# A change to a kernel

A Trainium2 kernel in raw Bass. Each change is traced through the code before it is run; then its result is given, and at the end why.

## The inputs

From the reference program:

~~~python
D_MODEL = 2048
BATCH = 1
SEQ = 256
DEPTH = 1
DEC_BATCH = 8
DEC_SEQ = 4
PAST_LEN = 256
PAGE_SIZE = 128
N_HEADS = 16
HEAD_DIM = 64
D_ATTN = N_HEADS * HEAD_DIM
D_CONV = 1024
CONV_W = 3
D_FF = ((8 * D_MODEL // 3 + 255) // 256) * 256
Q_BLOCK = 128
RMS_EPS = 1e-6
ATTN_SCALE = HEAD_DIM ** -0.5
FORGET_BIAS_INIT = 4.0
IN_SIZES = (D_ATTN, D_ATTN, D_ATTN, N_HEADS, D_CONV, D_CONV, D_CONV, D_MODEL, D_MODEL)
N_IN = sum(IN_SIZES)
kernel_name = "fox_shortconv_gated_hybrid_step"
_drawn_inputs = setup_inputs
def setup_inputs(seed: int = 0) -> dict:
    key = jax.random.key(seed)
    ks = jax.random.split(key, 24)
    n_pages = PAST_LEN // PAGE_SIZE
    n_pool = (DEC_BATCH * n_pages * 5) // 4
    nrm = lambda k, shape, s=1.0: jax.random.normal(k, shape, jnp.float32) * s
    page_table = jax.random.permutation(ks[0], n_pool)[:DEC_BATCH * n_pages]
    page_table = page_table.reshape(DEC_BATCH, n_pages).astype(jnp.int32)
    return {
        "x_prompt": nrm(ks[1], (BATCH, SEQ, D_MODEL)),
        "x_sample": nrm(ks[2], (DEC_BATCH, DEC_SEQ, D_MODEL)),
        "cache_k": nrm(ks[3], (DEPTH, n_pool, PAGE_SIZE, N_HEADS, HEAD_DIM)),
        "cache_v": nrm(ks[4], (DEPTH, n_pool, PAGE_SIZE, N_HEADS, HEAD_DIM)),
        "cache_logf": jax.nn.log_sigmoid(FORGET_BIAS_INIT + nrm(ks[5], (DEPTH, n_pool, PAGE_SIZE, N_HEADS), 0.5)),
        "state_conv": nrm(ks[6], (DEPTH, DEC_BATCH, CONV_W - 1, D_CONV)),
        "page_table": page_table,
        "c_prompt": nrm(ks[7], (BATCH, D_MODEL)),
        "c_sample": nrm(ks[8], (DEC_BATCH, D_MODEL)),
        "w_ada": nrm(ks[9], (DEPTH, D_MODEL, 6 * D_MODEL), 0.5 * D_MODEL ** -0.5),
        "b_ada": nrm(ks[10], (DEPTH, 6 * D_MODEL), 0.02),
        "g_pre1": 1.0 + nrm(ks[11], (DEPTH, D_MODEL), 0.02),
        "w_in": nrm(ks[12], (DEPTH, D_MODEL, N_IN), D_MODEL ** -0.5),
        "b_f": FORGET_BIAS_INIT + nrm(ks[13], (DEPTH, N_HEADS), 0.5),
        "w_conv": nrm(ks[14], (DEPTH, CONV_W, D_CONV), CONV_W ** -0.5),
        "w_oa": nrm(ks[15], (DEPTH, D_ATTN, D_MODEL), D_ATTN ** -0.5),
        "w_ob": nrm(ks[16], (DEPTH, D_CONV, D_MODEL), D_CONV ** -0.5),
        "w_o": nrm(ks[17], (DEPTH, D_MODEL, D_MODEL), D_MODEL ** -0.5),
        "g_post1": 1.0 + nrm(ks[18], (DEPTH, D_MODEL), 0.02),
        "g_pre2": 1.0 + nrm(ks[19], (DEPTH, D_MODEL), 0.02),
        "w_ffn_in": nrm(ks[20], (DEPTH, D_MODEL, 2 * D_FF), D_MODEL ** -0.5),
        "w_ffn_out": nrm(ks[21], (DEPTH, D_FF, D_MODEL), D_FF ** -0.5),
        "g_post2": 1.0 + nrm(ks[22], (DEPTH, D_MODEL), 0.02),
    }
def setup_inputs(seed=0):
    import zlib
    import numpy as np
    out = dict(_drawn_inputs(seed))
    spreads = {}
    factors = {'cache_logf': 8.0, 'g_post1': 8.0, 'g_pre2': 23.221, 'g_post2': 33.091}
    for name, (base, spread) in spreads.items():
        noise = np.random.default_rng([zlib.crc32(name.encode()), seed]).standard_normal(out[name].shape)
        drawn = base * np.exp(spread * noise) if base else spread * noise
        out[name] = __import__('jax').numpy.asarray(drawn.astype(out[name].dtype))
    for name, factor in factors.items():
        out[name] = (out[name] * factor).astype(out[name].dtype)
    return out
~~~

## The kernel

This version passes the check below. Parts that the changes do not touch are left out, as marked.

~~~python
from contextlib import ExitStack, contextmanager
import numpy as np
import concourse.bass as bass
import concourse.mybir as mybir
from concourse.alu_op_type import AluOpType as ALU
F32 = mybir.dt.float32
F32R = mybir.dt.float32r
I32 = mybir.dt.int32
ACT = mybir.ActivationFunctionType
AX = mybir.AxisListType
P = 128
EPS = 1e-6
# ... lines 13 to 18 left out
class Own:
    def __init__(self, eng, sem):
        self.eng, self.sem, self.n, self.turn = eng, sem, 0, 0
    def mark(self, ins):
        ins.then_inc(self.sem, 1)
        self.n += 1
    def step(self):
        self.eng.sem_inc(self.sem, 1)
        self.n += 1
    def wait(self, n=None):
        self.eng.wait_ge(self.sem, (self.n if n is None else n) + self.turn)
# ... lines 30 to 38 left out
def layer(nc, x_prompt, x_sample, cache_k, cache_v, cache_logf, state_conv, page_table, c_prompt,
# ... lines 40 to 42 left out
    _, TP, D = x_prompt.shape
    SB, ST, _ = x_sample.shape
    TS = SB * ST
    NT = TP + TS
    _, POOL, PAGE, H, DH = cache_k.shape
    NPG = page_table.shape[1]
    DA = H * DH
# ... lines 50 to 52 left out
    KT = D // P
# ... lines 54 to 56 left out
    NC = 1 + SB
    NMOD = 6
    SCALE = DH ** -0.5
    PAST = NPG * PAGE
    assert PAGE == P and NPG == 2 and DH == 64 and TP == 2 * P and CW == 3 and KT == 16
# ... lines 62 to 64 left out
    CU = CF + H
# ... lines 66 to 71 left out
    X_DVE = 10
# ... lines 73 to 116 left out
    PIECE = 2
# ... lines 118 to 128 left out
    ROW_BANK = (4, 5, 4, 5, 6, 7, 6, 7, 2, 3, 7, 2)
    KEYS = PAST + TS
    CT = KA // 2
    ctx = ExitStack()
    with ctx:
# ... lines 134 to 136 left out
        at = [base]
        def place(name, shape, dt=F32, where=None):
            size = 4 * int(np.prod(shape[1:]))
            if where is None:
                where = at[0]
                at[0] += -(-size // 32) * 32
            assert where % 32 == 0, name
            return nc.alloc_sbuf_tensor_at(name, shape, dt, offset=where)
        ident = place("ident", [P, P])
# ... lines 146 to 154 left out
        sel = place("sel", [H, KA, 2 * ST])
# ... lines 156 to 158 left out
        cq = place("cq", [H, TS])
        lf = place("lf", [H, NT])
        lfr = place("lfr", [P, 3, H])
        bf = place("bf", [H, 1])
# ... lines 163 to 166 left out
        lfc = place("lfc", [P, SB, NPG, H], where=at[0] - -(-4 * NT // 32) * 32)
# ... lines 168 to 175 left out
        R = at[0]
# ... lines 177 to 195 left out
        st_rows = place("st_rows", [SB * 2, DC], where=off_act + D * 4 + 1024)
        xn = [place(f"xn{j}", [P, SK, NT], where=o_qkv + j * SK * NT * 4) for j in range(2)]
        o = o_qkv
        z_p = place("z_p", [P, KC, CW - 1 + TP], where=o); o += KC * (CW - 1 + TP) * 4
        z_s = place("z_s", [P, KC, SB, CW - 1 + ST], where=o); o += KC * SB * (CW - 1 + ST) * 4
        u_t = place("u_t", [P, MT, NT], where=o); o += MT * NT * 4
        conv = place("conv", [P, MT, NT], where=o); o += MT * NT * 4
        acc_C = place("acc_C", [P, MT, NT], where=o - MT * NT * 4)
        acc_B = place("acc_B", [P, MT, NT], where=tail)
        acc_u1 = place("acc_u1", [P, MT, NT], where=o_qkv + 3 * B_ACT8)
        acc_C1 = place("acc_C1", [P, MT, NT], where=o_qkv + 3 * B_ACT8 + MT * NT * 4)
        acc_half = (u_t, acc_C, acc_B, acc_u1, acc_C1)
        o = o_qkv + 20480
        lfz = place("lfz", [H, NT], where=o); o += NT * 4
        lfe = place("lfe", [H, NT], where=o); o += NT * 4
        st_T = place("st_T", [P, KC, SB, 2], where=o); o += KC * SB * 2 * 4
        wf = place("wf", [P, KT, H], where=o); o += KT * H * 4
        assert o <= o_qkv + 3 * B_ACT8
        z_end = place("z_end", [P, KC, 2 + 2 * SB], where=tail)
        z_rows = place("z_rows", [2 + 2 * SB, DC], where=tail + 576)
        assert tail + 576 + DC * 4 <= top
        o_hi = place("o_hi", [P, KA, NT], F32R, where=R)
        o_lo = place("o_lo", [P, KA, NT], F32R, where=R + B_ACT8)
        k_rows = place("k_rows", [P, 3, DA], where=R)
        upto = place("upto", [P, TP], where=R + 3 * DA * 4)
        after = place("after", [P, P], where=R + 3 * DA * 4 + TP * 4)
        suf = place("suf", [P, SB, NPG, H], where=R + 3 * DA * 4 + (TP + P) * 4)
# ... lines 223 to 229 stand in the diff
        v_rows = [place("v_rows0", [P, 2, 512], where=w + KA * KEYS * 4)]
        assert KA * KEYS * 4 + 2 * 512 * 4 <= 2 * SK * SN * 4
        w = off_split + 2 * SK * SN * 4
        v_rows.append(place("v_rows1", [P, 2, 512], where=w)); w += 2 * 512 * 4
        v_new = place("v_new", [TS, DA], where=w); w += DA * 4
        pT_s = place("pT_s", [P, 3 * P], where=w); w += 3 * P * 4
        pT_p = [place(f"pT_p{j}", [P, 3 * P], where=w + j * 3 * P * 4) for j in range(2)]; w += 6 * P * 4
        s_s = place("s_s", [P, KEYS], where=w); w += KEYS * 4
        assert w <= off_split + 2 * SPLIT * SK * SN * 4, w - off_split
        w = tail
        s_p = [place(f"s_p{j}", [P, 3 * P], where=w + j * 3 * P * 4) for j in range(2)]; w += 6 * P * 4
        o_s = place("o_s", [P, 2 * P], where=w); w += 2 * P * 4
        assert w <= top
        y_hi = place("y_hi", [P, KC, NT], F32R, where=o_qkv)
        y_lo = place("y_lo", [P, KC, NT], F32R, where=o_qkv + B_ACT8)
        m_T = place("m_T", [P, KT, NT], where=o_qkv + 2 * B_ACT8)
        gate_a = place("gate_a", [P, MT, NT], where=R + 2 * B_ACT8)
        gate_b = place("gate_b", [P, MT, NT], where=R + 2 * B_ACT8 + MT * NT * 4)
        r_T = place("r_T", [P, KT, NT], where=R)
        sq4b = place("sq4b", [P, SK, NT], where=off_act + (KT - SK) * NT * 4)
        x1A = place("x1A", [P, KT, NT], where=off_act + KT * NT * 4)
        ada_o = [place(f"ada_o{s}", [P, SK, SN], where=R + KT * NT * 4 + s * SK * SN * 4) for s in range(RAW)]
        assert R + KT * NT * 4 + RAW * SK * SN * 4 <= o_qkv + 2 * B_ACT8
        ada_t = [place(f"ada_t{s}", [P, SK, SN], where=o_qkv + 2 * B_ACT8 + s * SK * SN * 4) for s in range(2)]
        ada_t += ada_o[2:4]
        assert o_qkv + 2 * B_ACT8 + 2 * SK * SN * 4 <= tail
        hid = place("hid", [P, KF, NT], where=R)
# ... lines 257 to 260 left out
        bank = [ctx.enter_context(nc.psum_tensor(f"bank{b}", [P, 512], F32)) for b in range(8)]
# ... lines 262 to 268 left out
        raw_turn, mm_turn, ada_turn, bank_turn = (sem(n) for n in (
            "raw_turn", "mm_turn", "ada_turn", "bank_turn"))
# ... lines 271 to 280 left out
        x_upd, x_early, early_lo, x_act = sem("x_upd"), sem("x_early"), sem("early_lo"), sem("x_act")
        gate_done, m_done = sem("gate_done"), sem("m_done")
        f_ps, f_z, f_ln, f_lf, lfr_ps, lfr_done, cum_ps, cum_done = (sem(n) for n in (
            "f_ps", "f_z", "f_ln", "f_lf", "lfr_ps", "lfr_done", "cum_ps", "cum_done"))
# ... lines 285 to 304 left out
        def x_copied(kt):
            return (bank_turn, kt + 1) if kt < X_DVE else (x_act, kt - X_DVE + 1)
# ... lines 307 to 323 left out
        def sample_out(e):
            rows = slice(DH * e, DH * e + DH)
# ... lines 326 to 331 left out
        def _(sp):
# ... lines 333 to 395 left out
            def load_mix(i, t):
# ... lines 397 to 408 left out
                if t in (4, 10):
                    sp.wait_ge(raw_turn, N_MIX + PER_MIX * i + t + 1)
                    sp.sem_inc(own_sp, 1)
# ... lines 412 to 490 left out
        def _(pe):
            def product(n, first, last, G, kt0, hi, lo, buf, between=None, inside=None, tiles=SK):
                pe.wait_ge(raw_turn, RAW + n + 1)
                for mt in range(MT):
# ... lines 495 to 498 left out
                    if first:
                        pe.wait_ge(bank_turn, BT + MT * G + mt + 1)
                    cols = slice(mt * P, mt * P + P)
                    for a in range(tiles):
                        acc, kt = bank[mt][:, 0:NT], kt0 + a
                        pe.matmul(acc, w_hi[buf][:, a, cols], lo[:, kt, :], start=first and a == 0, stop=False)
                        pe.matmul(acc, w_hi[buf][:, a, cols], hi[:, kt, :], start=False, stop=False)
                        mm = pe.matmul(acc, w_lo[buf][:, a, cols], hi[:, kt, :], start=False,
                                       stop=last and a == tiles - 1)
                    mm.then_inc(mm_turn, 1)
            def ada_slot(q, use, ring=ada, full=ada_full, cols=slice(0, SN)):
                pe.wait_ge(full[q], 16 * use)
                for a in range(SK):
                    mm = pe.matmul(bank[4][32 * a:32 * a + 32, 0:cols.stop - cols.start], cT[:, SK * q + a, :],
                                   ring[q % len(ring)][:, a, cols],
                                   start=q == 0, stop=q == SK - 1, tile_position=(0, 32 * a))
                mm.then_inc(ada_turn, 1)
            def ada_transpose(g, tiles=MT):
                pe.wait_ge(ada_copied, g + 2)
                pe.wait_ge(ada_mods, g + 1)
                for m in range(tiles):
                    mm = pe.transpose(bank[5][:, m * P:m * P + P], ada_sb[:, m * P:m * P + P], ident[:, :])
                mm.then_inc(ada_T, 1)
            pe.sem_inc(mm_turn, MT * SPLIT)
            pe.sem_inc(ada_turn, RAW)
            pe.sem_inc(ada_T, 1)
# ... lines 525 to 530 left out
            for kt in range(KT):
                mm = pe.transpose(bank[6][:, NC * kt:NC * (kt + 1)], c_rows[:, kt * P:kt * P + P], ident[0:NC, 0:NC])
            mm.then_inc(cT_ps, 1)
            def turn_rows_in():
                pe.wait_ge(s_rows, 16 * 7)
                nv, nb = 4 * KT + CW * KC, NMOD * KT
                pe.transpose(bank[5][:, 0:nv], vec_rows[:, :], ident[0:nv, 0:nv])
                pe.transpose(bank[5][:, P:P + nb], b_rows[:, :], ident[0:nb, 0:nb])
                for kt in range(KC):
                    mm = pe.transpose(bank[5][:, 2 * P + 2 * SB * kt:2 * P + 2 * SB * (kt + 1)],
                                      st_rows[:, kt * P:kt * P + P], ident[0:2 * SB, 0:2 * SB])
                mm.then_inc(rows_ps, 1)
            def turn_x(kt):
# ... lines 544 to 546 left out
                for b in range(3):
                    rows = min(P, NT - b * P)
                    mm = pe.transpose(bank[kt % 4][:, b * P:b * P + rows], x_rows[0:rows, b, kt * P:kt * P + P],
                                      ident[0:rows, 0:rows])
                mm.then_inc(x_ps, 1)
# ... lines 552 to 579 left out
            for b in range(3):
                rows = min(P, NT - b * P)
                mm = pe.matmul(bank[7][:, b * P:b * P + rows], ones[0:rows, 0:P], diag[0:rows, b, 0:rows],
                               start=True, stop=True)
            mm.then_inc(diag_ps, 1)
# ... lines 585 to 638 left out
                ada_beside(A_B1, t, ada)
            pe.wait_ge(s_wf, 16)
            for k0 in range(0, KT, SK):
                for part in (a_lo, a_hi):
                    for a in range(SK):
                        mm = pe.matmul(bank[6][32 * a:32 * a + H, 0:NT], wf[:, k0 + a, :],
                                       part[:, k0 + a, :].bitcast(F32), start=k0 == 0 and part is a_lo,
                                       stop=k0 == KT - SK and part is a_hi, tile_position=(0, 32 * a))
            mm.then_inc(f_ps, 1)
            def turn_z():
                pe.wait_ge(z_ready, 1)
                pe.wait_ge(f_z, 1)
                for kt in range(KC):
                    mm = pe.transpose(bank[6 + kt // 4][0:2 + 2 * SB, (kt % 4) * P:(kt % 4) * P + P],
                                      z_end[:, kt, :], ident[:, :])
                mm.then_inc(z_ps, 1)
            def turn_lf():
                pe.wait_ge(f_lf, 1)
                pe.wait_ge(z_out, 1)
                for b in range(3):
                    rows = min(P, NT - b * P)
                    mm = pe.transpose(bank[6][0:rows, H * b:H * b + H], lf[:, b * P:b * P + rows], ident[0:H, 0:H])
                mm.then_inc(lfr_ps, 1)
            def sums_of_lf():
                pe.wait_ge(sums_ready, 1)
                pe.wait_ge(lfr_done, 1)
                pe.wait_ge(s_lfc, 16 * SB * NPG)
                pages = lfc[:, :, :, :]
# ... lines 667 to 678 stand in the diff
                pe.wait_ge(rowT_a, 1)
                pe.wait_ge(rowT_d, 1)
                for s in range(SB):
                    for pg in range(NPG):
                        c0 = (s % 2) * PAST + pg * P
                        mm = pe.transpose(bank[4 + s // 2][0:H, c0:c0 + P], suf[:, s, pg, :], ident[:, :])
                mm.then_inc(sufT_ps, 1)
            def turn_rows(n):
                name, half, b = ROWS[n]
                rows = min(P, NT - b * P)
                for j in range(4):
                    mm = pe.transpose(bank[ROW_BANK[n]][0:rows, j * P:j * P + P],
                                      (kT if name == "k" else vT)[:, 4 * half + j, b * P:b * P + rows], ident[:, :])
                mm.then_inc(rowT_ps, 1)
            def turn_k(s, ns):
                j = s % 2
                if ns[0] == 0:
                    pe.wait_ge(raw_full[2 * j], 16 * (R_PAGES + NPG * (s // 2 + 1)))
                    if s > 0:
                        pe.wait_ge(sK_a, 2 * s)
                        pe.wait_ge(sK_d, 2 * s)
                    if s > 1:
                        pe.wait_ge(sP_out, s - 1)
                        pe.wait_ge(sO_sb, s - 1)
                for n in ns:
                    if n == 2:
                        pe.wait_ge(sK_a, 2 * s + 1)
                    if n == 3:
                        pe.wait_ge(sK_d, 2 * s + 1)
                    for f in range(4):
                        mm = pe.transpose(bank[4 + n % 2][:, f * P:f * P + P], raw[2 * j][:, n, f * P:f * P + P],
                                          ident[:, :])
                    mm.then_inc(sK_ps, 1)
            def first_rows(mt):
# ... lines 713 to 718 left out
                if mt == 3:
                    pe.wait_ge(bank_turn, BT + MT * (G_QKV + 4))
                    turn_rows(6)
                    turn_rows(7)
            for u in range(QKV):
                t = u % PER_HALF
                product(N_QKV + u, t % 4 == 0, t % 4 == 3, G_QKV + u // 4, SK * (t % 4), a_hi, a_lo, u % SPLIT,
                        None, first_rows if u == QKV - 1 else None)
                if u in ADA_AT:
                    ada_group(A_QKV + ADA_AT.index(u))
                if u - 1 in ADA_AT:
                    ada_transpose(A_QKV + ADA_AT.index(u - 1))
                if u == 0:
                    turn_z()
                if u == 3:
                    turn_lf()
                if u == 19:
                    sums_of_lf()
                    pe.wait_ge(ada_copied, ADA_MAIN + 1)
                    pe.wait_ge(ada_mods, ADA_MAIN + 1)
                    pe.wait_ge(bank_turn, BT + MT * (G_QKV + 3))
                    turn_rows(0)
                    turn_rows(1)
                if u == 20:
                    turn_suf()
                if u == 21:
                    pe.wait_ge(sufT_done, 1)
                    pe.wait_ge(bank_turn, BT + MT * (G_QKV + 6))
                    for n in range(2, 6):
                        turn_rows(n)
            def scores(s):
                if s >= SB:
                    return
# ... lines 752 to 761 stand in the diff
                              tile_position=(DH * j, 0), skip_group_check=True)
                for j in range(2):
                    rows = slice(DH * j, DH * j + DH)
                    pe.matmul(bank[j][:, P:3 * P], qT[rows, s, P:TP], kT[rows, s, 0:TP], start=False, stop=True,
                              tile_position=(DH * j, 0), skip_group_check=True).then_inc(S_ps, 1)
            def turn_p(s, j):
                pe.wait_ge(S_norm, 2 * s + j + 1)
                if s > 0:
                    pe.wait_ge(PT_out, 2 * s + j - 1)
                for b in range(3):
                    mm = pe.transpose(bank[(2, 7)[j]][:, b * P:b * P + P], s_p[j][:, b * P:b * P + P], ident[:, :])
                mm.then_inc(PT_ps, 1)
            def pair_out(s):
                pe.wait_ge(PT_out, 2 * s + 2)
                if s > 0:
                    pe.wait_ge(O_lo, s)
                v, c0 = v_rows[s // 4], s % 4 * P
                for j in range(2):
                    pe.matmul(bank[3][DH * j:DH * j + DH, 0:TP], v[:, 0, c0 + DH * j:c0 + DH * j + DH],
                              pT_p[j][:, 0:TP], start=True, stop=False, tile_position=(0, DH * j))
                for j in range(2):
                    mm = pe.matmul(bank[3][DH * j:DH * j + DH, P:TP], v[:, 1, c0 + DH * j:c0 + DH * j + DH],
                                   pT_p[j][:, TP:3 * P], start=False, stop=True, tile_position=(0, DH * j))
                mm.then_inc(O_ps, 1)
            def sample_scores(s):
                j = s % 2
                pe.wait_ge(sK_a, 2 * s + 2)
# ... lines 789 to 795 left out
                for c in range(CT):
                    pe.matmul(bank[6][32 * c:32 * c + 32, 0:KEYS], selq[:, c, :], cumk[:, s, :], start=True, stop=False,
                              tile_position=(0, 32 * c))
                for r in range(2):
                    for c in range(CT):
                        mm = pe.matmul(bank[6][32 * c:32 * c + 32, 0:KEYS], q_bd[:, c, 32 * r:32 * r + 32],
                                       KTs[j][:, 2 * c + r, :], start=False, stop=r == 1, tile_position=(0, 32 * c))
                mm.then_inc(sS_ps, 1)
            def turn_s(s):
# ... lines 805 to 809 left out
                for pg in range(2):
                    pe.transpose(bank[4][:, pg * P:pg * P + P], s_s[:, pg * P:pg * P + P], ident[:, :])
                pe.transpose(bank[4][0:TS, PAST:PAST + P], s_s[:, PAST:KEYS], ident[:, :]).then_inc(sP_ps, 1)
            def sample_values(s):
# ... lines 814 to 820 left out
                for blk in range(3):
                    for c in range(CT):
                        acc, cols = bank[5][32 * c:32 * c + 32, 0:TP], slice(blk * P + 32 * c, blk * P + 32 * c + 32)
# ... lines 824 to 827 left out
                        mm = pe.matmul(acc, lhs, rhs, start=blk == 0, stop=blk == 2, tile_position=(0, 32 * c),
                                       skip_group_check=True)
                mm.then_inc(page_used, 1)
            def turn_o(s):
# ... lines 832 to 838 left out
                pe.transpose(bank[6][:, 0:P], o_s[:, 0:P], ident[:, :])
                pe.transpose(bank[6][:, 2 * P - 2 * ST:3 * P - 2 * ST], o_s[:, P:2 * P], ident[:, :]).then_inc(sOT, 1)
            pe.wait_ge(bank_turn, BT + MT * G_MIX + 2)
# ... lines 842 to 846 left out
            pe.wait_ge(bank_turn, BT + MT * (G_MIX + 1))
# ... lines 848 to 922 left out
            for p in range(PIECES):
                pe.wait_ge(sq_done, Q_X1 + p + 1)
                for a in range(PIECE):
                    mm = pe.matmul(bank[7][:, 0:NT], ones[:, 0:P], (sq4, sq4b)[p // 2 % 2][:, PIECE * (p % 2) + a, :],
                                   start=False, stop=p == PIECES - 1 and a == PIECE - 1)
                mm.then_inc(ms_ps, 1)
# ... lines 929 to 957 left out
            for c in range(4):
                pe.wait_ge(x_upd, 4 + 2 * c + 2)
                for b in range(3):
# ... lines 961 to 963 left out
                    for j in range(4):
                        mm = pe.transpose(bank[n % 4][0:rows, j * P:j * P + P],
                                          xT[:, 4 * c + j, b * P:b * P + rows], ident[:, :])
                    mm.then_inc(y_ps, 1)
                    n += 1
        @block.scalar
        def _(act):
            own = Own(act, own_act)
            act.sem_inc(ada_copied, 1)
# ... lines 973 to 1035 left out
            def first_round(n):
                if n == 2 * EARLY:
                    act.wait_ge(bank_turn, BT + MT * (G_UCB + n + 1))
                for mt in range(MT):
                    groups_done(N_UCB + n, mt)
                    nc.scalar.copy(acc_half[round_of(n)[0]][:, mt, :], bank[mt][:, 0:NT]).then_inc(bank_turn, 1)
            first_root()
            for kt in range(X_DVE, KT):
                act.wait_ge(x_ps, kt + 1)
                nc.scalar.copy(xT[:, kt, :], bank[kt % 4][:, 0:NT]).then_inc(x_act, 1)
# ... lines 1046 to 1078 left out
            act.dma_start(wf[:, :, :], w_in[0, :, CF:CF + H].rearrange("(k p) n -> p k n", p=P)).then_inc(s_wf, 16)
# ... lines 1080 to 1087 left out
            for mt in range(MT):
                groups_done(N_B1 + SK - 1, mt)
                nc.scalar.copy(yT[:, MT + mt, :], bank[mt][:, 0:NT]).then_inc(bank_turn, 1)
# ... lines 1091 to 1095 left out
            def evict(u, mt):
# ... lines 1097 to 1099 left out
                if t // 4 == 0:
                    nc.scalar.mul(dst, bank[mt][:, 0:NT], SCALE).then_inc(bank_turn, 1)
                else:
                    nc.scalar.copy(dst, bank[mt][:, 0:NT]).then_inc(bank_turn, 1)
# ... lines 1104 to 1113 left out
            for u in range(QKV):
# ... lines 1115 to 1121 left out
                if u == 21:
                    act.wait_ge(sufT_ps, 1)
                    act.wait_ge(fixed, 1)
                    for b in range(4):
                        ins = nc.scalar.copy(cumk[0:H, 2 * b:2 * b + 2, 0:PAST],
                                             bank[4 + b][0:H, :].rearrange("p (s n) -> p s n", s=2))
# ... lines 1128 to 1230 left out
            def mix_turn(i, last, first=False):
                for t in range(PER_MIX):
# ... lines 1233 to 1241 left out
                    if t in (3, 9):
                        if t == 9:
                            act.wait_ge(m_done, i + 1)
                        for mt in range(MT):
                            groups_done(n, mt)
                            nc.scalar.activation((gate_a if t == 3 else gate_b)[:, mt, :], bank[mt][:, 0:NT],
                                                 ACT.Sigmoid).then_inc(bank_turn, 1)
# ... lines 1249 to 1255 left out
            def gated(dst, n, i, done):
                for mt in range(MT):
# ... lines 1258 to 1264 left out
                    nc.scalar.copy(dst[:, kt, TP:NT].rearrange("p a n -> p (a n)"),
                                   bank[mt][:, TP:NT]).then_inc(bank_turn, 1)
# ... lines 1267 to 1312 left out
            def f1_turn(i, ga=None, first=False, last=False):
                for t in range(PER_F1):
# ... lines 1315 to 1321 left out
                    if t == 3:
                        act.wait_ge(bank_turn, BT + MT * (G_F1 + 2 * i + 1))
# ... lines 1324 to 1334 left out
            def split_f1(t):
                act.wait_ge(mm_turn, MT * (SPLIT + N_F2 + t - RAW + 1))
                if t < 2:
                    act.wait_ge(bank_turn, BT + MT * (G_F1 + 2 * (t + 1) + 1))
# ... lines 1339 to 1363 left out
        def _(dve):
            own = Own(dve, own_dve)
            tt, ts, stt = nc.vector.tensor_tensor, nc.vector.tensor_scalar, nc.vector.scalar_tensor_tensor
            def split_lo(n, s, buf):
                dve.wait_ge(hi_done, n + 1)
                tt(w_lo[buf][:, :, :], raw[s][:, :, :], w_hi[buf][:, :, :].bitcast(F32),
                   ALU.subtract).then_inc(raw_turn, 1)
# ... lines 1371 to 1374 left out
            def cond(tile, k0, kts):
                return tile[:, k0:k0 + kts, 1:NC].unsqueeze(3).broadcast_to([P, kts, SB, ST])
            dve.sem_inc(raw_turn, RAW)
            dve.sem_inc(m_done, 1)
            dve.sem_inc(sqr_done, MT)
            dve.sem_inc(ada_mods, 1)
# ... lines 1381 to 1384 left out
            tt(cT[:, :, 0:NC], bank[6][:, 0:KT * NC].rearrange("p (k r) -> p k r", k=KT), c_sig[:, :, :],
               ALU.mult).then_inc(cT_ready, 1)
# ... lines 1387 to 1393 left out
            def copy_x(kt):
                dve.wait_ge(x_ps, kt + 1)
                nc.vector.tensor_copy(xT[:, kt, :], bank[kt % 4][:, 0:NT]).then_inc(bank_turn, 1)
            def refine_root(n):
                dve.wait_ge(root_done, n)
                own.wait()
                own.mark(tt(sq4[:, 0, :], sq4[:, 1, :], rstd[:, :], ALU.mult))
                own.wait()
                own.mark(tt(sq4[:, 0, :], sq4[:, 0, :], rstd[:, :], ALU.mult))
                own.wait()
                stt(rstd[:, :], sq4[:, 0, :], 1.5, rstd[:, :], ALU.add, ALU.mult).then_inc(rstd_ready, 1)
                dve.wait_ge(rstd_ready, n)
            def first_root():
                dve.wait_ge(sumsq_done, 4)
                ts(small[:, 0:3], small[:, 12:15], 1.0 / D, EPS, ALU.mult, ALU.add).then_inc(ms_done, 1)
                dve.wait_ge(root_done, 1)
                own.mark(tt(small[:, 6:9], small[:, 0:3], small[:, 3:6], ALU.mult))
                own.wait()
                own.mark(tt(small[:, 6:9], small[:, 6:9], small[:, 3:6], ALU.mult))
                own.wait()
                own.mark(ts(small[:, 6:9], small[:, 6:9], -0.5, 1.5, ALU.mult, ALU.add))
                own.wait()
                own.mark(tt(small[:, 6:9], small[:, 6:9], small[:, 3:6], ALU.mult))
                own.wait()
                for b in range(3):
                    ins = ts(diag[:, b, :], ident[:, :], small[:, 6 + b:7 + b], None, ALU.mult)
# ... lines 1420 to 1424 left out
            def inverse_root(n, sums):
                dve.wait_ge(ms_ps, sums)
                dve.wait_ge(ms_done, n)
                own.mark(ts(sq4[:, 1, :], bank[7][:, 0:NT], -0.5 / D, None, ALU.mult))
# ... lines 1429 to 1434 left out
            def add_bias(lo_, hi_):
                own.mark(tt(mods[:, lo_:hi_, :], mods[:, lo_:hi_, :],
                            bT[:, lo_:hi_].unsqueeze(2).broadcast_to([P, hi_ - lo_, NC]), ALU.add))
                own.wait()
            def scaled(dst, g0, part, plus, k0=0, k1=KT):
                own.mark(stt(dst[:, k0:k1, :], mods[:, part * KT + k0:part * KT + k1, :], plus,
                             vecT[:, g0 + k0:g0 + k1].unsqueeze(2).broadcast_to([P, k1 - k0, NC]), ALU.add, ALU.mult))
                own.wait()
            def split_act_lo(n, src, kt, hi, lo, kd):
                dve.wait_ge(act_hi, n + 1)
                tt(lo[:, kd:kd + SK, :], src[:, bass.ds(kt, SK), :], hi[:, kd:kd + SK, :].bitcast(F32),
                   ALU.subtract).then_inc(act_lo, 1)
            def prepare_scale(visit, c, a0=0, a1=SK):
# ... lines 1448 to 1451 left out
                for a in range(a0, a1):
                    own.mark(stt(xn[c % 2][:, a, 0:TP], xT[:, SK * c + a, 0:TP], modA[:, SK * c + a, 0:1],
                                 rstd[:, 0:TP], ALU.mult, ALU.mult))
                v = xn[c % 2][:, a0:a1, TP:NT]
                own.mark(tt(v, xT[:, k0:k1, TP:NT], rstd[:, TP:NT].unsqueeze(1).broadcast_to([P, a1 - a0, TS]),
                            ALU.mult))
                own.wait()
                v = seqs(v, a1 - a0)
                own.mark(tt(v, v, cond(modA, k0, a1 - a0), ALU.mult))
# ... lines 1461 to 1472 left out
            def h_lo(c, h=None):
                k0 = SK * c
                for a0 in range(0, SK, PIECE) if h is None else (PIECE * h,):
                    dve.wait_ge(act_hi, (SK * c + a0) // PIECE + 1)
                    for a in range(a0, a0 + PIECE):
                        stt(a_lo[:, k0 + a, 0:TP], xn[c % 2][:, a, 0:TP], mods[:, k0 + a, 0:1],
                            a_hi[:, k0 + a, 0:TP].bitcast(F32), ALU.add, ALU.subtract)
                    ins = tt(a_lo[:, k0 + a0:k0 + a0 + PIECE, TP:NT], xn[c % 2][:, a0:a0 + PIECE, TP:NT],
                             a_hi[:, k0 + a0:k0 + a0 + PIECE, TP:NT].bitcast(F32), ALU.subtract)
                ins.then_inc(early_lo if h == 0 else act_lo, 1)
            def add_first(v):
                add_ada(v, SPARE + (v - SPARE) // 2 + SK * (1 - v % 2))
            def add_early(v):
                dve.wait_ge(ada_T, v + 2)
                src = bank[5][:, 0:HALF * P].rearrange("p (m j r) -> p m r j", m=HALF, j=4)[:, :, 0:NC, :]
                k0 = KT * (1 - v % 2) + v // 2 * HALF
                nc.vector.tensor_reduce(mods[:, k0:k0 + HALF, :], src, AX.X, ALU.add).then_inc(ada_mods, 1)
            def split_round(n):
                if n >= 2 * EARLY:
                    split_lo(N_UCB + n, n % RAW, n % SPLIT)
                    return
                dve.wait_ge(hi_done, N_UCB + n + 1)
                tt(w_lo[n % SPLIT][:, 0:HALF, :], raw[n % RAW][:, 0:HALF, :],
                   w_hi[n % SPLIT][:, 0:HALF, :].bitcast(F32), ALU.subtract).then_inc(raw_turn, 1)
            def later_round(n):
                dst = acc_half[round_of(n)[0]]
                if n in (EARLY, 2 * EARLY + 1):
                    dve.wait_ge(bank_turn, BT + MT * (G_UCB + n + 1))
                for mt in range(MT):
                    groups_done(N_UCB + n, mt)
                    tt(dst[:, mt, :], bank[mt][:, 0:NT], dst[:, mt, :], ALU.add).then_inc(bank_turn, 1)
            for kt in range(X_DVE):
# ... lines 1505 to 1515 stand in the diff
            h_lo(0, 0)
            split_round(1)
            split_round(2)
            add_early(2)
            prepare_scale(2, 0, HALF, SK)
            split_round(3)
            add_early(3)
            prepare_shift(3, 0, HALF, SK)
            h_lo(0, 1)
            for n in range(EARLY, 2 * EARLY):
                split_round(n)
                if n > EARLY:
                    later_round(n - 1)
            split_round(2 * EARLY)
            later_round(2 * EARLY - 1)
            add_first(4)
            prepare_scale(4, 1)
            split_round(2 * EARLY + 1)
            add_first(5)
            prepare_shift(5, 1)
            h_lo(1)
            split_round(2 * EARLY + 2)
            for c in (1, 2):
                n = EARLY + CUT * c
                later_round(n)
                split_round(n + 2)
                later_round(n + 1)
# ... lines 1543 to 1558 left out
            def make_z(half, u, C, n):
                dve.wait_ge(bank_turn, BT + MT * (G_UCB + n + 2))
                own.wait()
                for mt in range(MT):
                    kt = MT * half + mt
                    own.mark(tt(z_p[:, kt, CW - 1:CW - 1 + TP], C[:, mt, 0:TP], u[:, mt, 0:TP], ALU.mult))
                    own.mark(tt(z_s[:, kt, :, CW - 1:CW - 1 + ST], C[:, mt, TP:NT].rearrange("p (s t) -> p s t", s=SB),
                                u[:, mt, TP:NT].rearrange("p (s t) -> p s t", s=SB), ALU.mult))
                own.wait()
            def conv_taps(kt, mt, wc):
# ... lines 1569 to 1574 left out
                own.mark(ts(c_p, zp0, wc(0), None, ALU.mult))
                own.mark(ts(c_s, zs0, wc(0), None, ALU.mult))
                for tap in (1, 2):
                    zp, zs = z_at(tap)
                    own.wait()
                    own.mark(stt(c_p, zp, wc(tap), c_p, ALU.mult, ALU.add))
                    own.mark(stt(c_s, zs, wc(tap), c_s, ALU.mult, ALU.add))
# ... lines 1582 to 1596 left out
            dve.sem_inc(z_made, 1)
# ... lines 1598 to 1605 left out
            for mt in range(MT):
                own.mark(tt(yT[:, mt, :], acc_B[:, mt, :], conv[:, mt, :], ALU.mult))
# ... lines 1608 to 1615 left out
            own.mark(ts(lfz[:, :], bank[6][0:H, 0:NT], bf[:, 0:1], None, ALU.add))
            for a in range(1, SK):
                own.wait()
                own.mark(tt(lfz[:, :], bank[6][32 * a:32 * a + H, 0:NT], lfz[:, :], ALU.add))
            own.wait()
            own.mark(ts(lfe[:, :], lfz[:, :], -1.0, None, ALU.mult))
            own.wait()
            tt(lfe[:, :], lfe[:, :], lfz[:, :], ALU.min).then_inc(f_z, 1)
            dve.wait_ge(f_ln, 1)
            stt(lf[:, :], lfz[:, :], 0.0, lfe[:, :], ALU.min, ALU.subtract).then_inc(f_lf, 1)
            def copy_z():
                dve.wait_ge(z_ps, 1)
                own.mark(nc.vector.tensor_copy(z_rows[:, 0:512], bank[6][0:2 + 2 * SB, :]))
                nc.vector.tensor_copy(z_rows[:, 512:DC], bank[7][0:2 + 2 * SB, :]).then_inc(z_out, 1)
            def copy_lf():
                dve.wait_ge(lfr_ps, 1)
                for b in range(3):
                    rows = min(P, NT - b * P)
                    ins = nc.vector.tensor_copy(lfr[0:rows, b, :], bank[6][0:rows, H * b:H * b + H])
                ins.then_inc(lfr_done, 1)
            def new_sums():
                lfs = lf[:, TP:NT].rearrange("p (s t) -> p s t", s=SB)
                cqs = cq[:, :].rearrange("p (s t) -> p s t", s=SB)
                own.mark(nc.vector.tensor_copy(cqs[:, :, 0:1], lfs[:, :, 0:1]))
                for t in range(1, ST):
                    own.wait()
                    own.mark(tt(cqs[:, :, t:t + 1], cqs[:, :, t - 1:t], lfs[:, :, t:t + 1], ALU.add))
                own.wait()
            def copy_sums():
                dve.wait_ge(suf_ps, 1)
# ... lines 1646 to 1654 stand in the diff
                    own.mark(ts(cumk[0:H, s, PAST + ST * s:PAST + ST * s + ST], cq[:, at_], -1.0, None, ALU.mult))
                own.wait()
                dve.sem_inc(cum_done, 1)
            def copy_KT(s, n):
                if s >= SB:
                    return
                dve.wait_ge(sK_ps, 4 * s + n + 1)
                if s == 0:
                    groups_done(N_QKV + QKV - 2, MT - 1)
                if s == 1:
                    dve.wait_ge(rowT_ps, len(ROWS))
                if s > 1:
                    dve.wait_ge(sS_ps, s - 1)
                nc.vector.tensor_copy(KTs[s % 2][:, 4:8, (n // 2) * P:(n // 2) * P + P],
                                      bank[5][:, :].rearrange("p (f n) -> p f n", f=4)).then_inc(sK_d, 1)
            for u in range(QKV):
                n = N_QKV + u
                if u < QKV - 1:
                    split_lo(n + 1, (u + 1) % RAW, (u + 1) % SPLIT)
                if u < 2:
                    conv_tile(1, 2 * u)
                    conv_tile(1, 2 * u + 1)
                if u == 2:
                    dve.wait_ge(bank_turn, BT + MT * (G_B1 + 2))
                    own.wait()
                    for mt in range(MT):
                        ins = tt(yT[:, MT + mt, :], yT[:, MT + mt, :], conv[:, mt, :], ALU.mult)
# ... lines 1682 to 1704 left out
            def max_head(s, j):
# ... lines 1706 to 1717 left out
                ts(small[:, 4 * j:4 * j + 2], small[:, 4 * j:4 * j + 2], -1.0, None, ALU.mult).then_inc(S_max, 1)
            def norm_head(s, j):
# ... lines 1720 to 1722 left out
                own.mark(ts(s_p[j][:, 0:P], s_p[j][:, 0:P], small[:, 4 * j + 2:4 * j + 3], None, ALU.mult))
                ts(s_p[j][:, P:3 * P], s_p[j][:, P:3 * P], small[:, 4 * j + 3:4 * j + 4], None,
                   ALU.mult).then_inc(S_norm, 1)
            def max_sample(s):
# ... lines 1727 to 1729 left out
                ts(small[:, 8:9], small[:, 8:9], -1.0, None, ALU.mult).then_inc(sS_max, 1)
            def norm_sample(s):
# ... lines 1732 to 1734 left out
                ts(s_s[:, :], s_s[:, :], small[:, 9:10], None, ALU.mult).then_inc(sS_norm, 1)
            def pair_lo(s):
# ... lines 1737 to 1739 left out
                tt(o_lo[:, s, 0:TP], bank[3][:, 0:TP], o_hi[:, s, 0:TP].bitcast(F32), ALU.subtract).then_inc(O_lo, 1)
            def sample_lo(s):
# ... lines 1742 to 1744 left out
                for e in range(2):
                    rows, src = sample_out(e)
                    ins = tt(sample_cols(o_lo, rows, s), src, sample_cols(o_hi, rows, s).bitcast(F32), ALU.subtract)
# ... lines 1748 to 1773 left out
            def mix_turn(i, last, first=False):
                for t in range(PER_MIX):
# ... lines 1776 to 1782 left out
                    if t == 5:
                        for mt in range(MT):
                            groups_done(n, mt)
                            tt(m_T[:, bass.ds(MT * i + mt, 1), :].rearrange("p a n -> p (a n)"), bank[mt][:, 0:NT],
                               gate_a[:, mt, :], ALU.mult).then_inc(bank_turn, 1)
# ... lines 1788 to 1790 left out
                    if t == 11:
                        for mt in range(MT):
                            groups_done(n, mt)
                            tt(gate_b[:, mt, :], bank[mt][:, 0:NT], gate_b[:, mt, :], ALU.mult).then_inc(bank_turn, 1)
                        dve.wait_ge(bank_turn, BT + MT * (G_MIX + 4 * i + 3 + 2))
# ... lines 1796 to 1805 left out
            def gate_samples(dst, c):
                v = seqs(dst[:, SK * c:SK * c + SK, TP:NT], SK)
                own.mark(tt(v, v, cond(modG, SK * c, SK), ALU.mult))
# ... lines 1809 to 1822 left out
            for t in range(PER_O):
                split_lo(N_O + PER_O * i + t + 1, (t + 1) % RAW, (t + 1) % SPLIT)
                if t == 1:
# ... lines 1826 to 1828 left out
                    dve.wait_ge(bank_turn, BT + MT * (G_O + i + 1))
# ... lines 1830 to 1835 left out
            def add_normed(src, done, before_last):
                def times(p):
# ... lines 1838 to 1842 left out
                    own.mark(tt(v, v, rstd[:, :].unsqueeze(1).broadcast_to([P, PIECE, NT]), ALU.mult))
# ... lines 1844 to 1851 left out
            def h2_lo(p):
                k0 = PIECE * p
                dve.wait_ge(act_hi, H_HI + 6 + p + 1)
                for kt in range(k0, k0 + PIECE):
                    stt(a_lo[:, kt, 0:TP], x1A[:, kt, 0:TP], mods[:, 3 * KT + kt, 0:1],
                        a_hi[:, kt, 0:TP].bitcast(F32), ALU.add, ALU.subtract)
                ins = tt(a_lo[:, k0:k0 + PIECE, TP:NT], x1A[:, k0:k0 + PIECE, TP:NT],
                         a_hi[:, k0:k0 + PIECE, TP:NT].bitcast(F32), ALU.subtract)
                if p % 2:
                    ins.then_inc(act_lo, 1)
            def last_r():
                dve.wait_ge(bank_turn, BT + MT * (G_F1 + 1))
# ... lines 1864 to 1867 left out
            for c in range(4):
                v = seqs(x1A[:, SK * c:SK * c + SK, TP:NT], SK)
                own.mark(tt(v, seqs(xT[:, SK * c:SK * c + SK, TP:NT], SK), cond(modA, SK * c, SK), ALU.mult))
            inverse_root(3, M_X1 + PIECES)
            own.wait()
            def h2_times_rstd(p):
# ... lines 1874 to 1876 left out
                own.mark(tt(v, v, rstd[:, :].unsqueeze(1).broadcast_to([P, PIECE, NT]), ALU.mult))
                own.wait()
                v = x1A[:, k0:k0 + PIECE, TP:NT].rearrange("p k (s t) -> p k s t", s=SB)
                tt(v, v, mods[:, 3 * KT + k0:3 * KT + k0 + PIECE, 1:NC].unsqueeze(3).broadcast_to(
# ... lines 1881 to 1886 left out
            def f1_turn(i, first=False, last=False, ga=None):
                for t in range(PER_F1):
# ... lines 1889 to 1902 left out
                    if t == 3:
                        for mt in range(MT):
                            dve.wait_ge(gate_done, MT * i + mt + 1)
                            tt(sg[:, mt, :], bank[mt][:, 0:NT], sg[:, mt, :], ALU.mult).then_inc(bank_turn, 1)
# ... lines 1907 to 1909 left out
                    if t == 7:
                        for mt in range(MT):
                            groups_done(n, mt)
                            tt(hid[:, bass.ds(MT * i + mt, 1), :].rearrange("p a n -> p (a n)"),
                               bank[mt][:, 0:NT], sg[:, mt, :], ALU.mult).then_inc(bank_turn, 1)
# ... lines 1915 to 1924 left out
            def gate_f(g):
                dve.wait_ge(bank_turn, BT + MT * (G_F2 + g + 2))
# ... lines 1927 to 1936 left out
            def last_f():
                dve.wait_ge(bank_turn, BT + MT * (G_END + 1))
# ... lines 1939 to 1943 left out
        def _(pool):
            own = Own(pool, own_pool)
            g = nc.gpsimd
            own.mark(g.memset(ident[:, :], 0.0))
# ... lines 1948 to 1954 left out
            g.affine_select(out=ident[:, :], in_=ident[:, :], compare_op=ALU.not_equal, fill=1.0, base=0,
# ... lines 1956 to 1967 left out
            own.mark(g.tensor_copy(selq[0:H, :, 0:4 * ST], sel[:, :, :].rearrange("h (c r) x -> h c (r x)", r=2)))
            g.tensor_copy(selq[32:32 + ST, :, 0:4 * ST], sel4[:, :, :].rearrange("u a t -> u (a t)").unsqueeze(1)
                          .broadcast_to([ST, CT, 4 * ST])).then_inc(pool_sel, 1)
# ... lines 1971 to 1981 left out
            for b in range(2):
                pool.dma_start(logf_prompt[0, 0, b * P:b * P + P, :], lfr[:, b, :]).then_inc(s_out, 16)
            pool.dma_start(logf_sample[0].rearrange("s t h -> (s t) h"), lfr[0:TS, 2, :]).then_inc(s_out, 16)
            pool.wait_ge(pool_sel, 1)
            pool.wait_ge(ada_turn, RAW + SK * ADA_MAIN)
            own.mark(g.memset(upto[:, :], 1.0))
            own.mark(g.memset(after[:, :], 1.0))
            own.wait()
            own.mark(g.affine_select(out=upto[:, 0:P], in_=upto[:, 0:P], compare_op=ALU.is_ge, fill=0.0, base=0,
# ... lines 1991 to 1996 left out
            own.mark(g.memset(cumk[0:H, :, PAST:KEYS], MASKED))
# ... lines 1998 to 2000 left out
            pool.sem_inc(fixed, 1)
            def samples_q(s):
                if s > 0:
                    pool.wait_ge(sS_ps, s)
                for e in range(2):
                    rows = slice(DH * e, DH * e + DH)
# ... lines 2007 to 2009 left out
            pool.wait_ge(bank_turn, BT + MT * (G_QKV + 5))
# ... lines 2011 to 2030 left out
def kernel(**inputs):
# ... lines 2032 to 2040 left out
    SB, ST, _ = arrays["in_x_sample"].shape
    L, _, _, H, DH = arrays["in_cache_k"].shape
    _, _, CP, DC = arrays["in_state_conv"].shape
    outs = [(B, T, D), (SB, ST, D), (L, B, T, H, DH), (L, B, T, H, DH), (L, B, T, H), (L, B, CP, DC),
            (L, SB, ST, H, DH), (L, SB, ST, H, DH), (L, SB, ST, H), (L, SB, CP, DC)]
# ... lines 2046 to 2050 left out
~~~

## The check

Each version is built for the chip and then run in the instruction-level simulator with its race detector on. The run must end, and the outputs must be finite and agree with the reference within bounds. A version can fail by a data race, a semaphore race, a deadlock, NaN or inf, wrong values, a read of memory that it has not written, or a refusal by the build. The simulator fills memory that was never written with NaN and refuses most reads of bytes that still belong to an earlier tile.

## Change 1, to the kernel above

~~~diff
--- before.py
+++ after.py
@@ -223,7 +223,8 @@
         w = R + 2 * B_ACT8
         cumk = place("cumk", [32 + ST, SB, KEYS], where=w); w += SB * KEYS * 4
         q_bd = place("q_bd", [P, CT, 80], where=w); w += CT * 80 * 4
-        ncum = place("ncum", [DH + H, 3 * P], where=w); w += 3 * P * 4
+        ncum = place("ncum", [32 + H, 3 * P], F32R, where=w); w += 3 * P * 4
+        pick = place("pick", [32 + H, H], F32R, where=w); w += H * 4
         assert w <= o_qkv, (w, o_qkv)
         w = off_split
         KTs = [place(f"KTs{j}", [P, KA, KEYS], where=x) for j, x in ((0, w), (1, o_qkv + 2 * B_ACT8))]
@@ -667,12 +668,9 @@
                 acc = bank[7][:, 0:SB * NPG * H].rearrange("p (s g h) -> p s g h", s=SB, g=NPG)
                 pe.matmul(acc, after[:, :], pages, start=True, stop=False)
                 pe.matmul(acc[:, :, 0, :], ones[:, 0:P], pages[:, :, 1, :], start=False, stop=True).then_inc(suf_ps, 1)
-                for p0 in (0, DH):
-                    acc = bank[6][p0:p0 + H, :]
-                    pe.matmul(acc[:, 0:TP], lfr[:, 0, :], upto[:, :], start=True, stop=False, tile_position=(0, p0))
-                    mm = pe.matmul(acc[:, P:TP], lfr[:, 1, :], upto[:, 0:P], start=False, stop=True,
-                                   tile_position=(0, p0))
-                mm.then_inc(cum_ps, 1)
+                acc = bank[6][0:H, :]
+                pe.matmul(acc[:, 0:TP], lfr[:, 0, :], upto[:, :], start=True, stop=False)
+                pe.matmul(acc[:, P:TP], lfr[:, 1, :], upto[:, 0:P], start=False, stop=True).then_inc(cum_ps, 1)
             def turn_suf():
                 pe.wait_ge(suf_done, 1)
                 pe.wait_ge(cum_done, 1)
@@ -752,10 +750,9 @@
                 if s > 0:
                     pe.wait_ge(S_max, 2 * s)
                 for j in range(2):
-                    r0 = DH * j
-                    pick = ident[r0:r0 + H, r0 + 2 * s + j:r0 + 2 * s + j + 1].broadcast_to([H, P])
-                    pe.matmul(bank[j][:, 0:3 * P], pick, ncum[r0:r0 + H, :], start=True, stop=False,
-                              tile_position=(r0, 0), skip_group_check=True)
+                    h = 2 * s + j
+                    pe.matmul(bank[j][:, 0:3 * P], pick[:, h:h + 1].broadcast_to([32 + H, P]), ncum[:, :],
+                              start=True, stop=False, skip_group_check=True)
                 for j in range(2):
                     rows = slice(DH * j, DH * j + DH)
                     pe.matmul(bank[j][:, 0:P], qT[rows, s, 0:P], kT[rows, s, 0:P], start=False, stop=True,
@@ -1505,11 +1502,11 @@
                 copy_x(kt)
             first_root()
             copy_rows_in()
-            dve.wait_ge(x_act, KT - X_DVE)
-            dve.sem_inc(bank_turn, KT - X_DVE)
             add_early(0)
             first_rstd()
             prepare_scale(0, 0, 0, HALF)
+            dve.wait_ge(x_act, KT - X_DVE)
+            dve.sem_inc(bank_turn, KT - X_DVE)
             split_round(0)
             add_early(1)
             prepare_shift(1, 0, 0, HALF)
@@ -1646,9 +1643,16 @@
                 nc.vector.tensor_copy(suf[:, :, :, :], bank[7][:, 0:SB * NPG * H].rearrange(
                     "p (s g h) -> p s g h", s=SB, g=NPG)).then_inc(suf_done, 1)
                 dve.wait_ge(cum_ps, 1)
-                for p0 in (0, DH):
-                    own.mark(ts(ncum[p0:p0 + H, 0:P], bank[6][p0:p0 + H, 0:P], -1.0, None, ALU.mult))
-                    own.mark(ts(ncum[p0:p0 + H, P:3 * P], bank[6][p0:p0 + H, 0:TP], -1.0, None, ALU.mult))
+                own.mark(nc.vector.memset(ncum[:, :].bitcast(F32), 0.0))
+                own.mark(nc.vector.tensor_copy(pick[:, :], ident[0:32 + H, 0:H]))
+                own.wait()
+                own.mark(nc.vector.tensor_copy(pick[32:32 + H, :], ident[32:32 + H, 32:32 + H]))
+                for c0, c1 in ((0, 0), (P, 0), (TP, P)):
+                    own.mark(ts(ncum[0:H, c0:c0 + P], bank[6][0:H, c1:c1 + P], -1.0, None, ALU.mult))
+                own.wait()
+                for c0, c1 in ((0, 0), (P, 0), (TP, P)):
+                    own.mark(stt(ncum[32:32 + H, c0:c0 + P], bank[6][0:H, c1:c1 + P], -1.0,
+                                 ncum[0:H, c0:c0 + P].bitcast(F32), ALU.mult, ALU.subtract))
                 dve.wait_ge(fixed, 1)
                 for s in range(SB):
                     at_ = slice(ST * s, ST * s + ST)
~~~

### Trace

1. The diff, in order.
   - `ncum` goes from `[DH + H, 3 * P]` F32 to `[32 + H, 3 * P]` F32R. `pick`, `[48, 16]` F32R, is placed after it.
   - `sums_of_lf` writes the prompt sums once, in bank 6 partitions 0..15. The copy at 64..79 and the tile positions go.
   - `scores` multiplies a broadcast column of `pick` (48 rows) by all of `ncum` into banks 0 and 1.
   - The DVE wait on `x_act` and its `bank_turn` increment of 6 move below `prepare_scale(0, 0, 0, HALF)`.
   - `copy_sums` builds `ncum` as a high part in rows 0..15 and a remainder in rows 32..47, and fills `pick`.

2. Does `assert w <= o_qkv` still hold? NT = 288 and KEYS = 288. `cumk` takes 8*288*4 = 9216 bytes, `q_bd` 4*80*4 = 1280, `ncum` 1536 and `pick` 64, together 12096. With B_ACT8 = 9216 the end is R + 30528. The kept assertion on `ada_o` has 18432 + 4*8192 = 51200 (`ada_o[2:4]` needs RAW of at least 4) against o_qkv - R + 18432, so o_qkv - R is at least 32768. That leaves 2240 bytes. The new start, R + 30464, is a multiple of 32 past R. It fits.

3. Do the 64 bytes of `pick` meet another tenant? `gate_a` and `gate_b` end 9216 bytes past R + 2*B_ACT8, while `pick` starts at 12032. `k_rows`, `upto`, `after` and `suf` end at R + 14848. `ada_o[1]` spans R + 26624 to R + 34816 and holds both `ncum` and `pick`, so a refill that is held off `ncum` is held off `pick`. Earlier tenants are in left-out lines.

4. Bank 6 sums. `acc[:, 0:TP]` starts from `lfr[:, 0, :]` and `upto`, and `acc[:, P:TP]` adds block 1. The first clears quadrant 0 of the bank and sets bits in columns 0..255; the second finds bits set in 128..255 and adds. `cum_ps` sits on the last matmul, and matmuls complete in program order, so 1 covers both. Nothing printed reads partitions 64..79 any longer.

5. The DVE writes. `memset` covers rows 0..47, columns 0..383. The copy of `ident[0:48, 0:16]` gives `pick` ones on rows 0..15 and zeros on rows 16..47. `own.wait()` follows, and only then is `pick[32:48]` overwritten by `ident[32:48, 32:48]`, an identity of 16. The pairs (0,0), (128,0), (256,128) reproduce the old layout: columns 128..383 hold sums 0..255. A second `own.wait()` orders the high parts before the `stt` that reads them. The Trainium skill's VectorE page says the drain does not make a same-engine read-after-write safe, and here each such pair has its semaphore.

6. Are values kept? The `stt` gives (sum * -1) - high, the remainder, written as F32R. Column h of `pick` has ones at rows h and 32 + h, so the matmul yields high + remainder of head h. First trip s=0, j=0: h=0. Middle s=4, j=1: h=9, rows 9 and 41. Last s=7, j=1: h=15, rows 15 and 47. The old code picked head 2s + j too. Rows 16..31 contribute 0 * 0, and the memset wrote them, so no NaN enters.

7. Operand rules. Each `stt` has one PSUM and one SBUF input, so neither the limit of one PSUM tensor input nor the hang with two SBUF inputs applies. Starts are 0 and 32, and output and input starting in different quadrants only holds the instruction. The widths are 4 bytes. Both matmul operands are F32R; 384 columns fit a bank. The memset goes through `bitcast(F32)` into a tile read later as F32R; zero needs no rounding. Whether the builder traces such a producer is something the Trainium skill does not say.

8. Does PE see the new bytes finished? Marks grow from 4 to 9, and `own.wait()` before `dve.sem_inc(cum_done, 1)` uses the running count, so it includes both `pick` writes and the three `stt`. `turn_suf` has `pe.wait_ge(cum_done, 1)` and precedes every `scores` call. The same wait keeps the later writes to bank 6 behind the DVE reads; the rows turned between go to banks 4 and 5, and `turn_rows(4)` waits on `sufT_done`.

9. Could row tiles collide in bank 1? The old pick matmul for j=1 sat at row position 64, as the following `qT`/`kT` matmul does. The new one starts at row 0 with 48 rows, then the matmul at `(64, 0)` adds to bank 1. The skill's PSUM page warns that two TensorE writes from different row tiles of one tiling mode into one bank and quadrant collide. The same page notes that float32r matmuls force the full column group; it does not state their row tile. Between the two stands the j=0 `qT`/`kT` matmul, in rows 0..63. It cannot stream through those rows until the pick matmul for j=1 has streamed, and the j=1 matmul is issued after it. Matmuls start and end in order. A genuine overlap of writes is therefore unlikely, though no semaphore separates them. This stays a residual risk.

10. Is bank reuse across pairs kept? For s > 0, `pe.wait_ge(S_max, 2 * s)` remains before both starts, and `S_ps` remains on the last matmul of each j. Both heads' starting matmuls precede any accumulation, in separate banks. Their sums survive.

11. The moved increment. `bank_turn` stands at 10 after `copy_x` 0..9, and 16 comes later now. Who needs more than 10 in between? `x_copied` sends kt of 10 and above to `x_act`, which ACT raises itself. The first UCB product needs a `raw_turn` from `split_round(0)`, still after the increment. `add_early(0)` waits on `ada_T`, whose printed chain is `ada_copied` and `ada_mods`. `prepare_scale(0, 0, 0, HALF)` reads xT tiles 0 and 1, copied by DVE. ACT adds to `bank_turn` only after products, so the increments keep their order. Lines 552..579 are left out; no printed wait forms a cycle.

12. Weighing. Space, layout, values, initialization and the moved increment close. The riskiest new access is the 48-row matmul into bank 1 before the row-64 one; in-order matmuls with the row-0 `qT`/`kT` matmul between them is what closes it, less firmly than a semaphore. A builder objection to the bitcast memset comes next. The forecast is a pass.

Verdict before the run: it passes the check (chance of passing: 77 in 100).

### Result

The version failed with a data race.

~~~text
PsumBankConflict: PSUM bank conflict (core 0): PE WRITE(bank1) and the earlier PE WRITE(bank1) both use PSUM bank 1, partitions 0-31, and nothing orders them: the earlier instruction is PE instruction #2892 and engine PE is only synchronized with PE instructions through #2854. PSUM collision: two Tensor Engine matmuls from different row tiles (stationary operands at SBUF partitions 0 and 64, tiling mode 64x128) write the same PSUM bank quadrant (partitions 0-127 and 0-127) without ordering. The PE array runs different row tiles of one tiling mode concurrently; on trn2 this is NRT error 1004 (PSUM_COLLISION) at 4 or more fp32 columns per matmul and silently wrong sums at 1-2 columns.
Prior Instruction I-4640 :  PE Matmult out=[dt.float32@bank1_set:[[512, 128], [1, 384]]] in=[dt.float32r@ncum_124_set:[[384, 48], [1, 384]], dt.float32r@pick_125_set+1:[[16, 48], [0, 128]]] start_tensor_calc=True stop_tensor_calc=False tile_size=(64, 128) tile_position=(0, 0) 
Current Instruction I-4642 :  PE Matmult out=[dt.float32@bank1_set:[[512, 128], [1, 128]]] in=[dt.float32@kT_88_set+147456:[[2304, 64], [1, 128]], dt.float32@qT_87_set+147456:[[2304, 64], [1, 128]]] start_tensor_calc=False stop_tensor_calc=True tile_size=(64, 128) tile_position=(64, 0) 
~~~

## Trying a fix

Step 9 found it and left it open: I-4640, the `pick` matmul at row 0, and I-4642, the `qT`/`kT` matmul at row 64, share mode 64x128 and bank 1. Head j=1 needs `pick` and `ncum` at row 64, so that bank 1 stays in one row tile.

~~~diff
--- before.py
+++ after.py
@@ -224,6 +224,6 @@
         cumk = place("cumk", [32 + ST, SB, KEYS], where=w); w += SB * KEYS * 4
         q_bd = place("q_bd", [P, CT, 80], where=w); w += CT * 80 * 4
-        ncum = place("ncum", [32 + H, 3 * P], F32R, where=w); w += 3 * P * 4
-        pick = place("pick", [32 + H, H], F32R, where=w); w += H * 4
+        ncum = place("ncum", [DH + 32 + H, 3 * P], F32R, where=w); w += 3 * P * 4
+        pick = place("pick", [DH + 32 + H, H], F32R, where=w); w += H * 4
         assert w <= o_qkv, (w, o_qkv)
         w = off_split
@@ -752,6 +752,7 @@
                 for j in range(2):
                     h = 2 * s + j
-                    pe.matmul(bank[j][:, 0:3 * P], pick[:, h:h + 1].broadcast_to([32 + H, P]), ncum[:, :],
-                              start=True, stop=False, skip_group_check=True)
+                    rows = slice(DH * j, DH * j + 32 + H)
+                    pe.matmul(bank[j][:, 0:3 * P], pick[rows, h:h + 1].broadcast_to([32 + H, P]), ncum[rows, :],
+                              start=True, stop=False, tile_position=(DH * j, 0), skip_group_check=True)
                 for j in range(2):
                     rows = slice(DH * j, DH * j + DH)
@@ -1645,5 +1646,5 @@
                 dve.wait_ge(cum_ps, 1)
                 own.mark(nc.vector.memset(ncum[:, :].bitcast(F32), 0.0))
-                own.mark(nc.vector.tensor_copy(pick[:, :], ident[0:32 + H, 0:H]))
+                own.mark(nc.vector.tensor_copy(pick[0:32 + H, :], ident[0:32 + H, 0:H]))
                 own.wait()
                 own.mark(nc.vector.tensor_copy(pick[32:32 + H, :], ident[32:32 + H, 32:32 + H]))
@@ -1654,4 +1655,7 @@
                     own.mark(stt(ncum[32:32 + H, c0:c0 + P], bank[6][0:H, c1:c1 + P], -1.0,
                                  ncum[0:H, c0:c0 + P].bitcast(F32), ALU.mult, ALU.subtract))
+                own.wait()
+                own.mark(nc.vector.tensor_copy(ncum[DH:DH + 32 + H, :], ncum[0:32 + H, :].bitcast(F32)))
+                own.mark(nc.vector.tensor_copy(pick[DH:DH + 32 + H, :], pick[0:32 + H, :].bitcast(F32)))
                 dve.wait_ge(fixed, 1)
                 for s in range(SB):
~~~

Both j=1 streams now start at row 64 in mode 64x128, and both j=0 streams at row 0, so each bank sees one row tile per pair. The copies follow an `own.wait()`, and the wait before `cum_done` counts them. Bytes per partition are unchanged. Rows 64..111 copy rows 0..47, zeros included, so values hold. The remaining risks are a 48-row copy to another start partition and earlier tenants of the added rows; both look small. Chance of passing: 90 in 100.

The patched version passed the check.

The run bears out the cause: with all three `j=1` matmuls of a pair starting at row 64, the race detector reports nothing, though the patched version was not run on a chip. The earlier tenants of the added rows of `ncum` and `pick` stand partly in left-out lines, so for them the text rests on the run. The patch cures the fault. It gives up the single copy of the sums in `ncum` that the change had arranged: rows 64..111 repeat rows 0..47, at the price of two DVE copies and one more `own.wait()`. The bank 6 sums stay written once.

## Why change 1 failed

The rule that decides the case is in the message and in the Trainium skill's PSUM page: different row tiles of one tiling mode may not write one bank and quadrant unless something orders them. In the passing kernel, `r0 = DH * j` with `tile_position=(r0, 0)` started the pick matmul of a head at the same row as its two `qT`/`kT` matmuls.

The rule is a chip rule: measured as error 1004, or wrong sums at 1 to 2 columns. This exact sequence on a chip is not run.

The trace in hindsight. Step 9 found the pair, wrongly judged an overlap of the writes unlikely, and left it as a residual risk. It said the `j=0` `qT`/`kT` matmul "cannot stream through those rows until the pick matmul for j=1 has streamed", and took in-order start and end as separation of the writes.

Streaming in is not the end of writing: the TensorE skill page lets one matmul's drain overlap the next one's fill, and measures different row tiles starting about 4 ns apart. The `(64, 0)` matmul may therefore start right behind the `j=0` one while the pick's last columns drain. The PSUM page cited in the same step leaves the ordering of row tiles to software, so a missing semaphore was the finding.

The step also did not settle the row tile of the pick. Its operands lie on partitions 0..47, and the message gives its tile as 64x128 at `(0, 0)`, the same tiling mode as the `(64, 0)` matmul; the removed `r0 = DH * j`, at which both operands started and which `tile_position=(r0, 0)` named, had put the `j=1` pick at row 64. Step 12 took the argument of step 9 as what closes the access, so the 77 was too high. Step 7 gives a wrong ground for a hold: a hold compares start quadrants with those of earlier instructions, not an output with its own input. The case does not turn on it. The recounted numbers of steps 2, 3, 6 and 8 hold.

To carry over. When a change alters the contraction rows or the tile position of a matmul, compare its row tile with every other matmul that writes the same PSUM bank and quadrant with no wait between the two. Program order, even with another matmul between, does not order two row tiles of one tiling mode.
